# A change to a kernel

A Trainium2 kernel in Tile. Each change is traced through the code before it is run; then its result is given, and at the end why.

## The inputs

From the reference program:

~~~python
D_MODEL = 1024
BATCH = 1
SEQ = 256
DEPTH = 2
HEAD_DIM = 64
ROPE_DIM = HEAD_DIM // 4
ROPE_THETA = 500000.0
RMS_EPS = 1e-6
Q_BLOCK = 128
NEG_INF = -1e30
POS_BIG = 1e30
MOBA_HEADS = 6
MOBA_BLOCK = 256
MOBA_TOPK = 3
NSA_HEADS = 4
NSA_CMP_LEN = 32
NSA_CMP_STRIDE = 16
NSA_CMP_HIDDEN = 4 * HEAD_DIM
NSA_SLC_BLOCK = 64
NSA_SLC_TOPN = 16
NSA_WINDOW = 512
FOX_HEADS = 6
N_BRANCH = 3
MOBA_W = MOBA_HEADS * HEAD_DIM
NSA_W = NSA_HEADS * HEAD_DIM
FOX_W = FOX_HEADS * HEAD_DIM
IN_SPLITS = (MOBA_W,) * 4 + (NSA_W,) + (HEAD_DIM,) * 6 + (3 * NSA_HEADS, NSA_W) + (FOX_W,) * 3 + (FOX_HEADS, FOX_W, N_BRANCH * D_MODEL)
IN_COLS = sum(IN_SPLITS)
ATTN_SCALE = HEAD_DIM ** -0.5
kernel_name = "hybrid_moba_nsa_fox_gated"
_drawn_inputs = setup_inputs
def setup_inputs(seed: int = 0) -> dict:
    key = jax.random.key(seed)
    ks = jax.random.split(key, 16)
    f32 = jnp.float32
    def nrm(k, shape, scale):
        return jax.random.normal(k, shape, f32) * scale
    cmp_in = NSA_CMP_LEN * HEAD_DIM
    return {
        'x': nrm(ks[0], (BATCH, SEQ, D_MODEL), 1.0),
        'norm_g': 1.0 + nrm(ks[1], (DEPTH, D_MODEL), 0.02),
        'w_in': nrm(ks[2], (DEPTH, D_MODEL, IN_COLS), D_MODEL ** -0.5),
        'b_f': 3.0 + nrm(ks[3], (DEPTH, FOX_HEADS), 0.5),
        'b_gate': nrm(ks[4], (DEPTH, N_BRANCH * D_MODEL), 0.01),
        'moba_qk_g': 1.0 + nrm(ks[5], (DEPTH, 2, HEAD_DIM), 0.02),
        'nsa_q_g': 1.0 + nrm(ks[6], (DEPTH, HEAD_DIM), 0.02),
        'nsa_k_g': 1.0 + nrm(ks[7], (DEPTH, 3, HEAD_DIM), 0.02),
        'fox_qk_g': 1.0 + nrm(ks[8], (DEPTH, 2, HEAD_DIM), 0.02),
        'cmp_pe': nrm(ks[9], (DEPTH, 2, NSA_CMP_LEN, HEAD_DIM), 0.1),
        'cmp_w1': nrm(ks[10], (DEPTH, 2, cmp_in, NSA_CMP_HIDDEN), cmp_in ** -0.5),
        'cmp_w2': nrm(ks[11], (DEPTH, 2, NSA_CMP_HIDDEN, HEAD_DIM), NSA_CMP_HIDDEN ** -0.5),
        'w_up_moba': nrm(ks[12], (DEPTH, MOBA_W, D_MODEL), MOBA_W ** -0.5),
        'w_up_nsa': nrm(ks[13], (DEPTH, NSA_W, D_MODEL), NSA_W ** -0.5),
        'w_up_fox': nrm(ks[14], (DEPTH, FOX_W, D_MODEL), FOX_W ** -0.5),
        'w_out': nrm(ks[15], (DEPTH, D_MODEL, D_MODEL), D_MODEL ** -0.5),
    }
def setup_inputs(seed=0):
    import zlib
    import numpy as np
    out = dict(_drawn_inputs(seed))
    spreads = {}
    factors = {'norm_g': 6.865,
     'b_gate': 8.0,
     'moba_qk_g': 8.0,
     'nsa_q_g': 8.0,
     'nsa_k_g': 8.0,
     'fox_qk_g': 8.0,
     'cmp_pe': 4.179}
    for name, (base, spread) in spreads.items():
        noise = np.random.default_rng([zlib.crc32(name.encode()), seed]).standard_normal(out[name].shape)
        drawn = base * np.exp(spread * noise) if base else spread * noise
        out[name] = __import__('jax').numpy.asarray(drawn.astype(out[name].dtype))
    for name, factor in factors.items():
        out[name] = (out[name] * factor).astype(out[name].dtype)
    return out
~~~

## The kernel

This version passes the check below. Parts that the changes do not touch are left out, as marked.

~~~python
from contextlib import ExitStack
import numpy as np
import concourse.bass as bass
import concourse.tile as tile
from concourse import mybir
from concourse._compat import with_exitstack
F32 = mybir.dt.float32
F32R = mybir.dt.float32r
AF = mybir.ActivationFunctionType
ALU = mybir.AluOpType
AX = mybir.AxisListType
PSUM = bass.MemoryType.PSUM
S, D, L, HD = 256, 1024, 2, 64
KD = D // 128
NT = S // 128
# ... lines 16 to 18 left out
MH, NH, FH = 6, 4, 6
CL, CS, CH = 32, 16, 256
# ... lines 21 to 23 left out
C_MQ, C_MK, C_MV, C_MZ = 0, 384, 768, 1152
C_NQ, C_KW = 1536, 2048
C_FQ, C_FK, C_FV, C_FF = 2444, 2828, 3212, 3596
C_GL = 3986
K_TRI, K_MASK, K_CMASK, K_CM01 = 0, 128, 384, 448
K_COS, K_SIN, K_CROPE, K_SEL, K_E = 512, 544, 576, 608, 640
K_END = 648
def shape_tables():
# ... lines 32 to 45 left out
    for n in range(NT):
        r = slice(n * 128, n * 128 + 128)
# ... lines 48 to 54 left out
    for kv in range(2):
        for part in range(2):
            for j in range(NCMP):
                k[(kv * 2 + part) * 16 + j, K_SEL + kv * NCMP + j] = 1.0
    for h in range(FH):
        k[h::32, K_E + h] = 1.0
    return np.eye(128, dtype=np.float32), k
@with_exitstack
def trunk(ctx, tc, x, norm_g, w_in, b_f, b_gate, moba_qk_g, nsa_q_g, nsa_k_g, fox_qk_g,
          cmp_pe, cmp_w1, cmp_w2, w_up_moba, w_up_nsa, w_up_fox, w_out, ident_d, tabs_d, out):
    nc = tc.nc
    V, A, G, T = nc.vector, nc.scalar, nc.gpsimd, nc.tensor
    HEADS, LAG_S, LAG_P = 2, 3.0, 1.2
    ctx.enter_context(tc.manual_schedule(engines={mybir.EngineType.PE}))
# ... lines 69 to 75 stand in the diff
    pacc = ctx.enter_context(tc.tile_pool(name="pacc", bufs=4, space=PSUM))
    pat = ctx.enter_context(tc.tile_pool(name="pat", bufs=3, space=PSUM))
    po = ctx.enter_context(tc.tile_pool(name="po", bufs=1, space=PSUM))
    ident = const.tile([128, 128], F32, name="ident")
    nc.scalar.dma_start(ident, ident_d)
    xs = []
    for t in range(NT):
        xt = const.tile([128, D], F32, name=f"x{t}")
        nc.sync.dma_start(xt, x[0, t * 128:(t + 1) * 128, :])
        xs.append(xt)
    rows = const.tile([L * KD, 128], F32, name="rows")
    nc.scalar.dma_start(rows, norm_g.rearrange("l (k p) -> (l k) p", p=128))
    tabs = const.tile([128, K_END], F32, name="tabs")
# ... lines 89 to 91 left out
    bfb = const.tile([128, L, FH], F32, name="bfb")
    per = const.tile([CL, L, 2, HD], F32, name="per")
# ... lines 94 to 97 left out
    peT = const.tile([128, L, CL], F32, name="peT")
    ngc = const.tile([128, 16], F32, name="ngc")
    selr = const.tile([128, FH], F32R, name="selr")
# ... lines 101 to 105 left out
    def small_loads():
        nc.scalar.dma_start(tabs, tabs_d)
        for r0, src, n in ((0, moba_qk_g, 4), (4, nsa_q_g, 2), (6, nsa_k_g, 6), (12, fox_qk_g, 4)):
            nc.scalar.dma_start(grow[r0:r0 + n], bcast(src, 0, (HD, n), (0, 2), (1, HD)))
            nc.scalar.dma_start(gbc[:, r0:r0 + n, :], bcast(src, 0, (0, 128), (HD, n), (1, 16)))
        nc.scalar.dma_start(ncg, bcast(nsa_k_g, 0, (0, 16), (3 * HD, L), (1, HD)))
        nc.scalar.dma_start(bfb, bcast(b_f, 0, (0, 128), (FH, L), (1, FH)))
        nc.scalar.dma_start(per, cmp_pe.rearrange("l v i d -> i l v d"))
        nc.scalar.dma_start(w2s, cmp_w2.rearrange("l v (c p) d -> p l v c d", p=128))
    def gain_row(key, l):
        base, step = {"mq": (0, 2), "mk": (1, 2), "nq": (4, 1), "nc": (6, 3), "ns": (7, 3),
                      "nw": (8, 3), "fq": (12, 2), "fk": (13, 2)}[key]
        return base + l * step
    def first_consts():
        pg = pat.tile([128, 512], F32, name="at")
        T.transpose(pg[:, 0:16], rows, ident[0:16, 0:16])
        V.tensor_copy(ngc, pg[:, 0:16])
    def late_consts():
        V.memset(ones1, 1.0)
        G.memset(zer, 0.0)
        pg = pat.tile([128, 512], F32, name="at")
        T.transpose(pg[:, 0:16], grow.rearrange("p a d -> p (a d)"), ident[0:16, 0:16])
        for l in range(L):
            T.transpose(pg[:, 32 + l * 32:64 + l * 32],
                        per[:, l].rearrange("p v d -> p (v d)"), ident[0:CL, 0:CL])
        V.tensor_copy(gcol, pg[:, 0:16])
# ... lines 132 to 138 stand in the diff
    def after(i, others):
        for o in others:
            tc.add_manual_dep(i.ins, o.ins.name, nosync, reason="one table set after the other")
    clock = [0.0]
    running, waiting = [], []
    def unit(gen, deps=(), lag=1.5, limit=None):
        u = {"gen": gen, "deps": list(deps), "lag": lag, "limit": limit, "at": 0.0, "done": None}
        waiting.append(u)
        return u
# ... lines 148 to 153 left out
    def tick(us):
        clock[0] += us
        for u in list(running):
            if u["at"] <= clock[0]:
                advance(u)
        for u in list(waiting):
            if any(d["done"] is None or d["done"] + u["lag"] > clock[0] for d in u["deps"]):
                continue
            if u["limit"] and sum(r["limit"] is not None for r in running) >= u["limit"]:
                continue
            waiting.remove(u)
            running.append(u)
            advance(u)
    def finish(*us):
        while any(u["done"] is None for u in us):
            tick(0.25)
    AHEAD = 6
    tiles = []
    used = [0]
    def chunk(blocks, n):
        out_ = []
        for block in blocks:
            kk = max(b for _, b, _ in block)
            st = {"block": block, "n": n, "kk": kk}
            m = 1024 // n
            for k in range(0, kk, m):
                w_ = {"st": st, "k": k, "m": min(m, kk - k), "at": len(tiles)}
                tiles.append(w_)
                out_ += [(w_, i) for i in range(w_["m"])]
        return out_
    def split(w_):
        st = w_["st"]
        n, kk = st["n"], st["kk"]
        if "t" not in st:
            st["t"] = wst.tile([128, 2048], F32, name="st")
            v = st["t"][:, 0:kk * n].rearrange("p (k n) -> p k n", n=n)
            for a, b, src in st["block"]:
                if isinstance(src, tuple):
                    for r, s_ in src:
                        nc.sync.dma_start(v[r, a:b], s_)
                else:
                    nc.sync.dma_start(v[:, a:b], src)
        c = w_["m"] * n
        sv = st["t"][:, w_["k"] * n:w_["k"] * n + c]
        wh = wsp.tile([128, 1024], F32R, name="wh")
        wl = wsp.tile([128, 1024], F32R, name="wl")
        w_["h"], w_["l"] = wh[:, 0:c], wl[:, 0:c]
        A.activation(w_["h"], sv, AF.Copy)
        V.tensor_tensor(w_["l"], sv, w_["h"].bitcast(F32), op=ALU.subtract)
    def part(p):
        w_, i = p
        while used[0] < min(w_["at"] + AHEAD, len(tiles)):
            split(tiles[used[0]])
            used[0] += 1
        n = w_["st"]["n"]
        return w_["h"][:, i * n:(i + 1) * n], w_["l"][:, i * n:(i + 1) * n]
    def rows_of(w, k0, k1, c0, n):
        return w[k0 * 128:k1 * 128, c0:c0 + n].rearrange("(k p) n -> p k n", p=128)
    def cols(w, c0, n):
        return chunk([[(0, 4, rows_of(w, 0, 4, c0, n))], [(0, 4, rows_of(w, 4, 8, c0, n))]], n)
    def mm3(ps, sh, sl, wh, wl, first, last):
        T.matmul(ps, sh, wh, start=first, stop=False)
        T.matmul(ps, sh, wl, start=False, stop=False)
# ... lines 217 to 228 stand in the diff
        def tile_(nm):
            a = sm.tile([128, 16], F32, name=nm)[0:shape[0]]
            if len(shape) == 3:
                return a.rearrange("p (a b) -> p a b", a=shape[1])[:, :, 0:shape[2]]
            return a[:, 0:shape[1]]
        v, y, a = tile_("rs_v"), tile_("rs_y"), tile_("rs_a")
        V.tensor_scalar(v, src, mul, EPS, op0=ALU.mult, op1=ALU.add)
        after(A.activation(y, v, AF.Ln), pre)
        A.activation(y, y, AF.Exp, scale=-0.5)
        V.scalar_tensor_tensor(a, v, -0.5, y, op0=ALU.mult, op1=ALU.mult)
        V.tensor_tensor(a, a, y, op=ALU.mult)
        V.scalar_tensor_tensor(dst, a, 1.5, y, op0=ALU.add, op1=ALU.mult)
    def new_T():
        return [(pgs.tile([128, KD, 128], F32R, name="hT", tag="page"),
                 pgs.tile([128, KD, 128], F32R, name="lT", tag="page")) for _ in range(NT)]
    def transpose_split(dst, k0, blocks, gains=None):
        n = len(blocks)
        h, lo = dst[0][:, k0:k0 + n, :], dst[1][:, k0:k0 + n, :]
        ps = pat.tile([128, 512], F32, name="at")
        p3 = ps[:, 0:n * 128].rearrange("p (k c) -> p k c", k=n)
# ... lines 249 to 255 stand in the diff
        V.tensor_tensor(lo, p3, h.bitcast(F32), op=ALU.subtract)
    def blocks_of(a, k0, n):
        return [a[:, k * 128:(k + 1) * 128] for k in range(k0, k0 + n)]
    state = {"sigs": []}
    def layer(l):
        w = w_in[l]
        sh = {}
        exps, sigs = [], []
        def begin():
            sh["pre"] = A.preload_act_table_set("natural_log_exp_and_others")
            after(sh["pre"], state["sigs"])
            sh["om"] = [pgs.tile([128, D], F32, name=f"om{i}", tag="page") for i in range(NT)]
            sh["ssq"] = sm.tile([128, NT], F32, name="ssq")
# ... lines 269 to 282 stand in the diff
            sh["rtab"] = {}
            for key in ("nq", "ns", "nw", "mq", "mk"):
                g = gbc[:, gain_row(key, l), :]
                rt = lay.tile([128, NT, 2, 16], F32, name="rtab_" + key)
                cv = tabs[:, K_COS:K_COS + 32].rearrange("p (t c) -> p t c", t=NT)
                sv = tabs[:, K_SIN:K_SIN + 32].rearrange("p (t c) -> p t c", t=NT)
                G.tensor_tensor(rt[:, :, 0, :], cv, g[:, None, 0:16].to_broadcast([128, NT, 16]), op=ALU.mult)
                G.tensor_tensor(rt[:, :, 1, 0:8], sv[:, :, 0:8],
                                g[:, None, 8:16].to_broadcast([128, NT, 8]), op=ALU.mult)
                G.tensor_tensor(rt[:, :, 1, 8:16], sv[:, :, 8:16],
                                g[:, None, 0:8].to_broadcast([128, NT, 8]), op=ALU.mult)
                sh["rtab"][key] = rt
# ... lines 295 to 301 stand in the diff
            rr = sm.tile([128, NT, 8], F32, name="rr")[:, :, 0:nh]
            rsqrt(rr, ss[:, :, 0:nh], 1.0 / HD, (128, NT, nh))
            V.tensor_tensor(rr, rr, sh["r"][:, :, None].to_broadcast([128, NT, nh]), op=ALU.mult)
            return rr
        def rope(q, key, t, nh):
            tab = sh["rtab"][key]
            a = wk.tile([128, 6, 16], F32, name="rp_a")[:, 0:nh]
            b = wk.tile([128, 6, 16], F32, name="rp_b")[:, 0:nh]
            G.tensor_tensor(a, q[:, :, 0:16], tab[:, t, 0, :][:, None, :].to_broadcast([128, nh, 16]), op=ALU.mult)
            G.tensor_tensor(b[:, :, 0:8], q[:, :, 8:16],
                            tab[:, t, 1, 0:8][:, None, :].to_broadcast([128, nh, 8]), op=ALU.mult)
            G.tensor_tensor(b[:, :, 8:16], q[:, :, 0:8],
                            tab[:, t, 1, 8:16][:, None, :].to_broadcast([128, nh, 8]), op=ALU.mult)
            G.tensor_tensor(q[:, :, 0:16], a, b, op=ALU.add)
        def to_cols(q, dst, t, pairs, key):
            ps = pat.tile([128, 512], F32, name="at")
            p3 = ps[:, 0:pairs * 128].rearrange("p (k c) -> p k c", k=pairs)
            qf = q.rearrange("p h d -> p (h d)")
            for k in range(pairs):
                T.transpose(p3[:, k, :], qf[:, k * 128:(k + 1) * 128], ident)
            gr = gain_row(key, l)
            A.activation(dst[:, :, t * 128:(t + 1) * 128], p3, AF.Copy, scale=gcol[:, gr:gr + 1])
        def heads_scaled(ps, rr, col, nh, key):
# ... lines 325 to 333 left out
        def shared_scaled(ps, col, rr, i, key):
            res = []
            for t in range(NT):
                q = wk.tile([128, 6, HD], F32, name="qn", bufs=4)[:, 0:2]
                res.append(q)
# ... lines 339 to 344 left out
        def qk_post(key):
            ps = sh["ps_" + key]
# ... lines 347 to 351 left out
            yield 6.0
            for t in range(NT):
                to_cols(qs[t], sh["T_" + key], t, 3, key)
                yield 0.2
        def v_post(key):
            ps = sh["ps_" + key]
            sh[key] = pgs.tile([128, NT, 384], F32, name="v", tag="page")
            for t in range(NT):
                evac(ps, t, 0, 384, sh[key][:, t, :])
            yield 0
        def attend(qT, kTf, vf, h, bank, hb, rsum, bias=False):
            lo = (h % 2) * HD
            ps = pat.tile([128, 512], F32, name="at")
            p = wk.tile([128, 384], F32, name="p")
            pt = wk.tile([128, 384], F32, name="pt")
            keys = [(t, 128 * (t + 1), ps[:, t * 128:t * 128 + 128 * (t + 1)]) for t in range(NT)]
            for t, nk, sp in keys:
                qs = slice(t * 128, (t + 1) * 128)
                T.matmul(sp, qT[lo:lo + HD, h // 2, qs], kTf(lo)[:, 0:nk], start=True, stop=not bias)
                if bias:
                    r = slice(lo, lo + 38)
                    T.matmul(sp, selr[r, h:h + 1].to_broadcast([38, 128]), cneg[r, 0:nk], start=False, stop=False)
                    T.matmul(sp, cpos[r, qs], selr[r, h:h + 1].to_broadcast([38, nk]), start=False, stop=True)
            for t, nk, sp in keys:
                u = wk.tile([128, 256], F32, name="u")[:, 0:nk]
                nm = sm.tile([128, 1], F32, name="nm", bufs=4)
                V.tensor_tensor_reduce(out=u, in0=sp, in1=tabs[:, K_MASK + 256 - nk:K_MASK + 256],
                                       scale=-SCALE, scalar=BIG, op0=ALU.add, op1=ALU.min, accum_out=nm)
                exps.append(A.activation(p[:, t * 128:t * 128 + nk], u, AF.Exp, bias=nm, scale=-1.0,
                                         accum_out=rsum[:, t, hb:hb + 1]))
            yield LAG_S
            pts = pat.tile([128, 512], F32, name="at")
            for s in range(3):
                T.transpose(pts[:, s * 128:(s + 1) * 128], p[:, s * 128:(s + 1) * 128], ident)
            V.tensor_copy(pt, pts[:, 0:384])
            yield LAG_P
            T.matmul(bank[:, 0, hb, :], pt[:, 0:128], vf(0), start=True, stop=True)
            T.matmul(bank[:, 1, hb, :], pt[:, 128:256], vf(0), start=True, stop=False)
            T.matmul(bank[:, 1, hb, :], pt[:, 256:384], vf(1), start=False, stop=True)
        def new_bank(nh):
            b = po.tile([128, 512], F32, name="o")
            return b[:, 0:NT * nh * HD].rearrange("p (t h d) -> p t h d", t=NT, h=nh)
        def group(nh, head, close, deps):
            g = {}
            def run(i):
                if i == 0:
                    g["bank"] = new_bank(nh)
                    g["rsum"] = sm.tile([128, NT, 4], F32, name="rsum")[:, :, 0:nh]
                yield from head(i, g["bank"], g["rsum"])
                g["n"] = g.get("n", 0) + 1
                if g["n"] == nh:
                    close(g["bank"], g["rsum"])
            return [unit(run(i), deps, 1.5, HEADS) for i in range(nh)]
        def heads3(q, k, v, g, zc, bias, deps):
            def head(h3, bank, rsum):
                h = g * 3 + h3
                return attend(sh["T_" + q], lambda lo: sh["T_" + k][lo:lo + HD, h // 2, :],
                              lambda kt: sh[v][:, kt, h * HD:(h + 1) * HD], h, bank, h3, rsum, bias)
            def close(bank, rsum):
                V.reciprocal(rsum, rsum)
                for t in range(NT):
                    V.tensor_tensor(sh["om"][t][:, zc + g * 192:zc + g * 192 + 192].rearrange("p (h d) -> p h d", d=HD),
                                    bank[:, t], rsum[:, t, :, None].to_broadcast([128, 3, HD]), op=ALU.mult)
            return group(3, head, close, deps)
        def gated(bank, rsum, b, first=False):
            V.reciprocal(rsum, rsum)
            V.tensor_tensor(rsum, rsum, sh["ng"].rearrange("p t (h b) -> p t h b", b=3)[:, :, :, b], op=ALU.mult)
            for t in range(NT):
                o = sh["om"][t][:, 384:640].rearrange("p (h d) -> p h d", d=HD)
                g = rsum[:, t, :, None].to_broadcast([128, NH, HD])
# ... lines 422 to 428 stand in the diff
        def nsa_heads(b, v, deps):
            def head(h, bank, rsum):
                return attend(sh["nqT"], lambda lo: sh["kT2"][lo:lo + HD, b, :], lambda kt: sh[v][:, kt, :],
                              h, bank, h, rsum)
            return group(4, head, lambda bank, rsum: gated(bank, rsum, b + 1, b == 0), deps)
        def post_a():
            ps = sh["ps_a"]
            sh["nqT"] = lay.tile([128, 2, S], F32, name="nqT")
            sh["kT2"] = lay.tile([128, 2, S], F32, name="kT2")
            sh["kv"] = lay.tile([128, NT, 128], F32, name="kv")
            sh["vsl"] = lay.tile([128, NT, HD], F32, name="vsl")
            ss = new_ss()
            for t in range(NT):
                evac(ps, t, 256, 128, sh["kv"][:, t, :])
                sumsq(ss, ps, t, 0, 4)
                sumsq(ss, ps, t, 384, 1, h0=4)
                evac(ps, t, 448, HD, sh["vsl"][:, t, :])
            rr = head_factors(ss, 5)
            qs = heads_scaled(ps, rr, 0, 4, "nq")
            ks = shared_scaled(ps, 384, rr, 4, "ns")
            yield 7.0
# ... lines 450 to 455 left out
        def post_b():
# ... lines 457 to 465 left out
            ks = shared_scaled(ps, 0, head_factors(ss, 1), 0, "nw")
# ... lines 467 to 470 left out
            yield 5.0
            for t in range(NT):
                to_cols(ks[t], sh["kT2"][:, 1:2], t, 1, "nw")
                yield 0.2
        def cmp_tokens():
            Z = sh["Z"]
            yield 0
            ps = pat.tile([128, 512], F32, name="at")
            for t in range(NT):
                T.transpose(ps[:, t * 128:(t + 1) * 128], sh["kv"][:, t, :], ident)
            for v in range(2):
                zf = wk.tile([128, 16, 16], F32, name="zf", bufs=1)
                V.tensor_tensor(zf, ps[:, 0:S].rearrange("p (a b) -> p a b", b=16),
                                peT[:, l, v * 16:v * 16 + 16][:, None, :].to_broadcast([128, 16, 16]), op=ALU.add)
                for kv in range(2):
                    r = slice(kv * 64, kv * 64 + 64)
                    zh = Z[v][r, :, 2 * kv, :].rearrange("p o b -> p b o")
                    zl = Z[v][r, :, 2 * kv + 1, :].rearrange("p o b -> p b o")
                    A.activation(zh, zf[r], AF.Copy)
                    V.tensor_tensor(zl, zf[r], zh.bitcast(F32), op=ALU.subtract)
        def cmp_zeros():
            sh["Z"] = [pgs.tile([128, 16, 4, 16], F32R, name=f"Z{v}", tag="page") for v in range(2)]
# ... lines 493 to 517 stand in the diff
            yield 1.0
            ps = pat.tile([128, 512], F32, name="at")
            for c in range(2):
                T.matmul(ps[:, c * 32:c * 32 + 30], Us[0:63, c * 128:(c + 1) * 128],
                         tabs[0:63, K_SEL:K_SEL + 30], start=True, stop=True)
            hid = ps[:, 0:64].rearrange("p (c j) -> p c j", c=2)[:, :, 0:30]
            sg = sm.tile([128, 2, 30], F32, name="sg")
            hs = sm.tile([128, 2, 30], F32, name="hs")
            A.activation(sg, hid, AF.Exp, scale=-1.0)
            V.tensor_scalar(sg, sg, 1.0, None, op0=ALU.add)
            V.reciprocal(sg, sg)
            V.tensor_tensor(hs, hid, sg, op=ALU.mult)
            yield 3.0
            ps = pat.tile([128, 512], F32, name="at")
            for kv in range(2):
                for c in range(2):
                    T.matmul(ps[0:NCMP, kv * HD:(kv + 1) * HD], hs[:, c, kv * NCMP:(kv + 1) * NCMP],
                             w2s[:, l, kv, c, :], start=c == 0, stop=c == 1)
# ... lines 536 to 540 left out
            A.activation(vc, ps[0:NCMP, HD:2 * HD], AF.Copy)
            A.activation(jk, ps[0:NCMP, 0:HD], AF.Square, accum_out=ssc)
# ... lines 543 to 547 left out
            cr = tabs[0:NCMP, K_CROPE:K_CROPE + 32]
            G.tensor_tensor(ra, kc[:, :, 0:16], cr[:, None, 0:16].to_broadcast([NCMP, 2, 16]), op=ALU.mult)
            G.tensor_tensor(rb[:, :, 0:8], kc[:, :, 8:16], cr[:, None, 16:24].to_broadcast([NCMP, 2, 8]), op=ALU.mult)
            G.tensor_tensor(rb[:, :, 8:16], kc[:, :, 0:8], cr[:, None, 24:32].to_broadcast([NCMP, 2, 8]), op=ALU.mult)
            G.tensor_tensor(kc[:, :, 0:16], ra, rb, op=ALU.add)
            kcb = lay.tile([128, 2, 32], F32, name="kcb")
            vcb = lay.tile([128, 4, HD], F32, name="vcb")
            G.memset(kcb, 0.0)
            G.memset(vcb, 0.0)
            for h in range(4):
                A.activation(vcb[32 * h:32 * h + NCMP, h, :], vc, AF.Copy)
            yield 6.0
            ps = pat.tile([128, 512], F32, name="at")
            T.transpose(ps[:, 0:NCMP], kc.rearrange("p a d -> p (a d)"), ident[0:NCMP, 0:NCMP])
            for a in range(2):
                V.tensor_copy(kcb[a * 64:a * 64 + 64, a, 0:NCMP], ps[a * 64:a * 64 + 64, 0:NCMP])
            sh["kcb"], sh["vcb"] = kcb, vcb
        def cmp_heads():
            bank = new_bank(4)
            wc = lay.tile([128, NT, 4], F32, name="wc")
            for t in range(NT):
                ps = pat.tile([128, 512], F32, name="at")
                for hp in range(2):
                    T.matmul(ps[:, hp * 64:hp * 64 + 64], sh["nqT"][:, hp, t * 128:(t + 1) * 128],
                             sh["kcb"].rearrange("p a j -> p (a j)"), start=True, stop=True)
                s3 = ps[:, 0:128].rearrange("p (h j) -> p h j", j=32)
                uc = wk.tile([128, 4, 32], F32, name="uc")
                mc = sm.tile([128, 4], F32, name="mc")
                cm = tabs[:, K_CMASK + 32 * t:K_CMASK + 32 * t + 32]
                c1 = tabs[:, K_CM01 + 32 * t:K_CM01 + 32 * t + 32]
                V.tensor_tensor(uc, s3, cm[:, None, :].to_broadcast([128, 4, 32]), op=ALU.add)
                V.tensor_reduce(mc, uc, axis=AX.X, op=ALU.max)
                V.tensor_tensor(uc, uc, mc[:, :, None].to_broadcast([128, 4, 32]), op=ALU.subtract)
                exps.append(A.activation(uc, uc, AF.Exp, scale=SCALE))
                V.tensor_reduce(wc[:, t, :], uc, axis=AX.X, op=ALU.add)
                V.tensor_tensor(uc, uc, c1[:, None, :].to_broadcast([128, 4, 32]), op=ALU.mult)
                yield 3.0
                pt = pat.tile([128, 512], F32, name="at")
                T.transpose(pt[:, 0:128], uc.rearrange("p h j -> p (h j)"), ident)
                pc = wk.tile([128, 128], F32, name="pc")
                V.tensor_copy(pc, pt[:, 0:128])
                yield LAG_P
                T.matmul(bank[:, t].rearrange("p h d -> p (h d)"), pc, sh["vcb"].rearrange("p h d -> p (h d)"),
                         start=True, stop=True)
            gated(bank, wc, 0)
        def fz_post():
            ps = sh["ps_fz"]
            xf = sm.tile([128, NT, FH], F32, name="xf")
            mn = sm.tile([128, NT, FH], F32, name="mn")
            e = sm.tile([128, NT, FH], F32, name="e")
            d = sm.tile([128, NT, FH], F32, name="d")
            y = sm.tile([128, NT, FH], F32, name="y")
            for t in range(NT):
                V.scalar_tensor_tensor(xf[:, t, :], ps[t][:, 0:FH], sh["r"][:, t:t + 1], bfb[:, l, :],
# ... lines 602 to 604 left out
            exps.append(A.activation(e, e, AF.Exp))
            for t in range(NT):
                evac(ps, t, FH, 384, sh["z"][t][:, 640:1024])
# ... lines 608 to 617 left out
            yield 8.0
            ps = pat.tile([128, 512], F32, name="at")
            T.matmul(ps[0:FH, 0:128], y[:, 0, :], tri, start=True, stop=True)
            T.matmul(ps[0:FH, 128:256], y[:, 0, :], ones1, start=True, stop=False)
            T.matmul(ps[0:FH, 128:256], y[:, 1, :], tri, start=False, stop=True)
            cs = sm.tile([FH, S], F32, name="cs", bufs=1)
            A.activation(cs, ps[0:FH, 0:S], AF.Copy, scale=1.0 / SCALE)
            V.tensor_copy(cpos[0:FH], cs)
            hi = cpos[0:FH].bitcast(F32)
            for r in (0, 64):
                if r:
                    A.activation(cpos[r:r + FH], hi, AF.Copy)
                V.tensor_tensor(cpos[r + 32:r + 32 + FH], cs, hi, op=ALU.subtract)
                A.activation(cneg[r:r + FH], hi, AF.Copy, scale=-1.0)
                V.tensor_tensor(cneg[r + 32:r + 32 + FH], hi, cs, op=ALU.subtract)
# ... lines 633 to 639 stand in the diff
            b, n = divmod(c, 2)
            if c == 0:
                sh["gl"] = [[None] * 3 for _ in range(NT)]
            for t in range(NT):
                if n == 0:
                    sh["gl"][t][b] = pgs.tile([128, D], F32, name=f"gl{t}", tag="page")
                V.scalar_tensor_tensor(sh["gl"][t][b][:, n * 512:(n + 1) * 512], ps[t],
                                       sh["r"][:, t:t + 1], bg, op0=ALU.mult, op1=ALU.add)
        def gate_out(c):
# ... lines 649 to 655 stand in the diff
                after(i, exps)
                sigs.append(i)
                G.tensor_tensor(zc, zc, s_, op=ALU.mult)
                V.tensor_tensor(oc, oc, zc, op=ALU.mult)
            yield 5.0
            for t in range(NT):
                transpose_split(sh["oT"][t], c * 4, blocks_of(sh["om"][t], c * 4, 4))
                yield 0.2
        def gate_sig(b):
            for t in range(NT):
                i = A.activation(sh["gl"][t][b], sh["gl"][t][b], AF.Sigmoid)
                after(i, exps)
                sigs.append(i)
            yield 0
        def load_up(n):
            c = n * 512
            return chunk([
                [(0, 3, rows_of(w_up_moba[l], 0, 3, c, 512)), (3, 4, rows_of(w_up_nsa[l], 0, 1, c, 512))],
                [(0, 1, rows_of(w_up_nsa[l], 1, 2, c, 512)), (1, 4, rows_of(w_up_fox[l], 0, 3, c, 512))]], 512)
        def mm_up(n, parts):
            if n == 0:
                sh["mg"] = [pgs.tile([128, D], F32, name=f"mg{t}", tag="page") for t in range(NT)]
# ... lines 678 to 691 stand in the diff
            yield 3.0
            for t in range(NT):
                transpose_split(sh["mT"][t], n * 4, blocks_of(sh["mg"][t], n * 4, 4))
                yield 0.2
        def load_out():
            wo = w_out[l]
            return [chunk([[(0, 4, rows_of(wo, 4 * kh, 4 * kh + 4, n * 512, 512))]], 512)
                    for kh in range(2) for n in range(2)]
        def mm_out(parts, between):
            acc = [new_acc() for _ in range(2)]
            def steps(kh, n, t):
                for i in range(4):
                    h, lo = part(parts[kh * 2 + n][i])
                    k = kh * 4 + i
                    mm3(acc[n][t], sh["mT"][t][0][:, k, :], sh["mT"][t][1][:, k, :], h, lo, k == 0, k == KD - 1)
                    tick(3 * 0.215)
# ... lines 708 to 710 left out
            for t in range(NT):
                for n in range(2):
                    steps(1, n, t)
                    xn = xs[t][:, n * 512:(n + 1) * 512]
                    V.tensor_tensor(xn, xn, acc[n][t], op=ALU.add)
# ... lines 716 to 749 stand in the diff
                late_consts()
# ... lines 751 to 782 stand in the diff
            every = hs + h2 + [hc] + hm + hf
            for c in range(4):
                mm_gl(c, sh["gls"][c])
            finish(*every)
            g0, g1 = unit(gate_out(0)), unit(gate_out(1))
            unit(gate_sig(0))
            mm_gl(4, sh["gls"][4])
            unit(gate_sig(1))
            mm_gl(5, sh["gls"][5])
            unit(gate_sig(2))
            finish(g0, g1)
            mm_up(0, sh["ups"][0])
            m0 = unit(merged_T(0))
            mm_up(1, sh["ups"][1])
            m1 = unit(merged_T(1))
            finish(m0)
            state["sigs"] = sigs
            mm_out(sh["outs"], following)
            finish(m1)
        return {"queue": queue_loads, "begin": begin, "start": start, "run": run}
    layers = [layer(l) for l in range(L)]
    for ly in layers:
        ly["queue"]()
    first_consts()
    starts = []
# ... lines 808 to 814 stand in the diff
        now = list(starts)
        starts.clear()
        nxt = layers[l + 1] if l + 1 < L else None
        layers[l]["run"](now, lambda t: nxt and start(nxt, t))
_INS = ['x', 'norm_g', 'w_in', 'b_f', 'b_gate', 'moba_qk_g', 'nsa_q_g', 'nsa_k_g', 'fox_qk_g',
        'cmp_pe', 'cmp_w1', 'cmp_w2', 'w_up_moba', 'w_up_nsa', 'w_up_fox', 'w_out']
def kernel(**inputs):
    import concourse.bacc as bacc
    from concourse.bass_utils import run_bass_kernel_spmd
    ident, tabs = shape_tables()
    arrays = {n: np.ascontiguousarray(inputs[n]) for n in _INS}
    arrays["ident"] = ident
    arrays["tabs"] = tabs
    arrays = {f"in_{n}_dram": a for n, a in arrays.items()}
    nc = bacc.Bacc("TRN2", target_bir_lowering=False, num_devices=1)
    args = [nc.dram_tensor(n, a.shape, mybir.dt.from_np(a.dtype), kind="ExternalInput").ap()
            for n, a in arrays.items()]
    args.append(nc.dram_tensor("out_0_dram", (1, S, D), F32, kind="ExternalOutput").ap())
# ... lines 833 to 836 left out
~~~

## The check

Each version is built for the chip and then run in the instruction-level simulator with its race detector on. The run must end, and the outputs must be finite and agree with the reference within bounds. A version can fail by a data race, a semaphore race, a deadlock, NaN or inf, wrong values, a read of memory that it has not written, or a refusal by the build. The simulator fills memory that was never written with NaN and refuses most reads of bytes that still belong to an earlier tile. Tile gives a tile its slot at its first write; tiles of one tag take their slots in the order in which the code first writes them, while other ready work may be reordered; a deadlock over slots is found when the kernel is built.

## Change 1, to the kernel above

~~~diff
--- before.py
+++ after.py
@@ -69,7 +69,7 @@
     const = ctx.enter_context(tc.tile_pool(name="const", bufs=1))
     lay = ctx.enter_context(tc.tile_pool(name="lay", bufs=1))
     pgs = ctx.enter_context(tc.tile_pool(name="pgs", bufs=18))
-    wst = ctx.enter_context(tc.tile_pool(name="wst", bufs=2))
+    wst = ctx.enter_context(tc.tile_pool(name="wst", bufs=3))
     wsp = ctx.enter_context(tc.tile_pool(name="wsp", bufs=6))
     wk = ctx.enter_context(tc.tile_pool(name="wk", bufs=2))
     sm = ctx.enter_context(tc.tile_pool(name="sm", bufs=2))
@@ -132,7 +132,7 @@
         for s in (0, 64):
             V.memset(gcol[s:s + 16, 0:12], 1.0)
         V.tensor_copy(peT, pg[:, 32:96].rearrange("p (l i) -> p l i", l=L))
-        V.tensor_copy(selr, tabs[:, K_E:K_E + FH])
+        G.tensor_copy(selr, tabs[:, K_E:K_E + FH])
         G.tensor_copy(cpos, zer.to_broadcast([128, S]))
         G.tensor_copy(cneg, zer.to_broadcast([128, S]))
     nosync = mybir.DependencyInfo(mybir.DependencyClass.NoSync, mybir.DependencyReason.DATA)
@@ -217,12 +217,15 @@
         T.matmul(ps, sl, wh, start=False, stop=last)
     def new_acc():
         return [pacc.tile([128, 512], F32, name="acc") for _ in range(NT)]
-    def dense(ps, act, parts, n, ks=None, order=None):
-        ks = list(ks if ks is not None else range(len(parts)))
+    def dense(ps, act, parts, n, half=0, ks=None, order=None):
+        whole = ks is not None or len(parts) == KD
+        ks = list(ks) if ks is not None else [half * 4 + i for i in range(len(parts))]
         for i, t in order or [(i, t) for i in range(len(parts)) for t in range(NT)]:
             h, lo = part(parts[i])
             k = ks[i]
-            mm3(ps[t][:, 0:n], act[t][0][:, k, :], act[t][1][:, k, :], h, lo, i == 0, i == len(parts) - 1)
+            first = i == 0 if whole else k == 0
+            last = i == len(parts) - 1 if whole else k == KD - 1
+            mm3(ps[t][:, 0:n], act[t][0][:, k, :], act[t][1][:, k, :], h, lo, first, last)
             if order or t == NT - 1:
                 tick(3 * n * 0.00042 * (1 if order else NT))
     def rsqrt(dst, src, mul, shape, pre=()):
@@ -249,7 +252,7 @@
         for k in range(n):
             T.transpose(p3[:, k, :], blocks[k], ident)
         if gains is not None:
-            f = wk.tile([128, 4, 128], F32, name="spl")[:, 0:n]
+            f = wk.tile([128, 4, 128], F32, name="tmp", bufs=4)[:, 0:n]
             V.tensor_tensor(f, p3, gains[:, :, None].to_broadcast([128, n, 128]), op=ALU.mult)
             p3 = f
         A.activation(h, p3, AF.Copy)
@@ -269,14 +272,14 @@
             sh["hT"] = new_T()
             sh["z"] = [pgs.tile([128, D], F32, name=f"z{t}", tag="page") for t in range(NT)]
         def start(t):
-            if l:
-                yield 1.2
+            yield 1.2 if l else 0
             for g in range(2):
                 transpose_split(sh["hT"][t], g * 4, blocks_of(xs[t], g * 4, 4),
                                 ngc[:, l * KD + g * 4:l * KD + g * 4 + 4])
                 yield 0.1
-            A.activation(sh["om"][t], xs[t], AF.Square, accum_out=sh["ssq"][:, t:t + 1])
         def start_r():
+            for t in range(NT):
+                A.activation(sh["om"][t], xs[t], AF.Square, accum_out=sh["ssq"][:, t:t + 1])
             sh["r"] = lay.tile([128, NT], F32, name="rt")
             rsqrt(sh["r"], sh["ssq"], 1.0 / D, (128, NT), [sh["pre"]])
         def rope_tables():
@@ -295,7 +298,7 @@
         def evac(ps, t, col, n, dst):
             A.activation(dst, ps[t][:, col:col + n], AF.Copy, scale=sh["r"][:, t:t + 1])
         def sumsq(ss, ps, t, col, nh, h0=0):
-            sq = wk.tile([128, 384], F32, name="sq")[:, 0:nh * HD]
+            sq = wk.tile([128, 384], F32, name="sq", bufs=1)[:, 0:nh * HD]
             A.activation(sq, ps[t][:, col:col + nh * HD], AF.Square, scale=sh["r"][:, t:t + 1])
             V.tensor_reduce(ss[:, t, h0:h0 + nh], sq.rearrange("p (h d) -> p h d", d=HD), axis=AX.X, op=ALU.add)
         def head_factors(ss, nh):
@@ -422,7 +425,7 @@
                 if first:
                     V.tensor_tensor(o, bank[:, t], g, op=ALU.mult)
                 else:
-                    tmp = wk.tile([128, 512], F32, name="tmp", bufs=3)
+                    tmp = wk.tile([128, 512], F32, name="tmp", bufs=4)
                     o1 = tmp[:, 0:256].rearrange("p (h d) -> p h d", d=HD)
                     V.tensor_tensor(o1, bank[:, t], g, op=ALU.mult)
                     G.tensor_tensor(o, o, o1, op=ALU.add)
@@ -493,25 +496,24 @@
             for z_ in sh["Z"]:
                 for r, k in ((slice(0, 64), 2), (slice(64, 128), 0)):
                     G.tensor_copy(z_[r, :, k:k + 2, :], zer[r][:, :, None, None].to_broadcast([64, 16, 2, 16]))
-        def load_w1():
-            blocks = []
-            for i in range(4):
-                src = tuple((slice(kv * 64, kv * 64 + 64),
-                             cmp_w1[l, kv, i * 8 * HD:(i + 1) * 8 * HD, :].rearrange("(i d) n -> d i n", d=HD))
-                            for kv in range(2))
-                blocks.append([(0, 8, src)])
-            return chunk(blocks, CH)
-        def mm_w1(parts):
-            sh["U"] = pacc.tile([128, 512], F32, name="acc")
+        def load_w1(i):
+            src = tuple((slice(kv * 64, kv * 64 + 64),
+                         cmp_w1[l, kv, i * 8 * HD:(i + 1) * 8 * HD, :].rearrange("(i d) n -> d i n", d=HD))
+                        for kv in range(2))
+            return chunk([[(0, 8, src)]], CH)
+        def mm_w1(b, ps):
+            if b == 0:
+                sh["U"] = po.tile([128, 512], F32, name="o")
             U = sh["U"][0:63, 0:CH]
-            for i in range(CL):
-                h, lo = part(parts[i])
+            for q in range(8):
+                i = b * 8 + q
+                h, lo = part(ps[q])
                 c, j = divmod(i, 16)
                 st = sh["Z"][c][:, j].rearrange("p k b -> p (k b)")[:, c:c + 63]
                 T.matmul(U, st, h, start=i == 0, stop=False)
                 T.matmul(U, st, lo, start=False, stop=i == CL - 1)
-                if i % 4 == 3:
-                    tick(8 * 0.125)
+                if q % 4 == 3:
+                    tick(8 * 0.11)
         def cmp_post():
             Us = wk.tile([64, CH], F32, name="zf", bufs=1)
             A.activation(Us[0:63], sh["U"][0:63, 0:CH], AF.Copy)
@@ -633,7 +635,7 @@
         def load_gl(c):
             return cols(w, C_GL + c * 512, 512)
         def mm_gl(c, parts):
-            bg = wk.tile([128, 512], F32, name="tmp", bufs=3)
+            bg = wk.tile([128, 512], F32, name="tmp", bufs=4)
             nc.sync.dma_start(bg, bcast(b_gate, l * 3 * D + c * 512, (0, 128), (1, 512)))
             ps = new_acc()
             dense(ps, sh["hT"], parts, 512)
@@ -649,7 +651,7 @@
             if c == 0:
                 sh["oT"] = new_T()
             for t in range(NT):
-                s_ = wk.tile([128, 512], F32, name="tmp", bufs=3)
+                s_ = wk.tile([128, 512], F32, name="tmp", bufs=4)
                 zc = sh["z"][t][:, c * 512:(c + 1) * 512]
                 oc = sh["om"][t][:, c * 512:(c + 1) * 512]
                 i = A.activation(s_, zc, AF.Sigmoid)
@@ -678,14 +680,14 @@
                 sh["mT"] = new_T()
             for b, (k0, k1) in enumerate(((0, 3), (3, 5), (5, 8))):
                 ps = new_acc()
-                dense(ps, sh["oT"], parts[k0:k1], 512, range(k0, k1))
+                dense(ps, sh["oT"], parts[k0:k1], 512, ks=range(k0, k1))
                 for t in range(NT):
                     g = sh["gl"][t][b][:, n * 512:(n + 1) * 512]
                     m = sh["mg"][t][:, n * 512:(n + 1) * 512]
                     if b == 0:
                         V.tensor_tensor(m, ps[t], g, op=ALU.mult)
                     else:
-                        tmp = wk.tile([128, 512], F32, name="tmp", bufs=3)
+                        tmp = wk.tile([128, 512], F32, name="tmp", bufs=4)
                         V.tensor_tensor(tmp, ps[t], g, op=ALU.mult)
                         (G if b == 1 else V).tensor_tensor(m, m, tmp, op=ALU.add)
         def merged_T(n):
@@ -716,34 +718,42 @@
                     if l == L - 1:
                         nc.sync.dma_start(out[0, t * 128:(t + 1) * 128, n * 512:(n + 1) * 512], xn)
                 between(t)
-        def proj(name, c0, n):
-            parts = cols(w, c0, n)
-            def mm(starts=None):
-                ps = sh["ps_" + name] = new_acc()
-                if starts is None:
-                    dense(ps, sh["hT"], parts, n)
+        parts = {}
+        PROJ = {"a": (C_NQ, 512), "b": (C_KW, 396), "mq": (C_MQ, 384), "mk": (C_MK, 384), "mv": (C_MV, 384),
+                "mz": (C_MZ, 384), "fq": (C_FQ, 384), "fk": (C_FK, 384), "fv": (C_FV, 384), "fz": (C_FF, 390)}
+        ORDER = ["a0", "a1", "mv0", "mv1", "w0", "b0", "w1", "b1", "w2", "mq0", "w3", "mq1", "mz0", "mz1",
+                 "mk0", "mk1", "fv0", "fv1", "fq0", "fq1", "fz0", "fz1", "fk0", "fk1"]
+        def queue_loads():
+            for o in ORDER:
+                name, b = o[:-1], int(o[-1])
+                if name == "w":
+                    parts[o] = load_w1(b)
                 else:
-                    for t in range(NT):
-                        finish(starts[t])
-                        dense(ps, sh["hT"], parts, n, order=[(i, t) for i in range(KD)])
-            return mm
-        def z_post():
-            for t in range(NT):
-                evac(sh["ps_mz"], t, 0, 384, sh["z"][t][:, 0:384])
-            yield 0
-        mm = {}
-        def queue_loads():
-            for name, c0, n in (("a", C_NQ, 512), ("mv", C_MV, 384), ("b", C_KW, 396)):
-                mm[name] = proj(name, c0, n)
-            sh["w1"] = load_w1()
-            for name, c0, n in (("mq", C_MQ, 384), ("mz", C_MZ, 384), ("mk", C_MK, 384),
-                                ("fv", C_FV, 384), ("fq", C_FQ, 384), ("fz", C_FF, 390), ("fk", C_FK, 384)):
-                mm[name] = proj(name, c0, n)
+                    c0, n = PROJ[name]
+                    parts[o] = chunk([[(0, 4, rows_of(w, 4 * b, 4 * b + 4, c0, n))]], n)
             sh["gls"] = [load_gl(c) for c in range(6)]
             sh["ups"] = [load_up(n) for n in range(2)]
             sh["outs"] = load_out()
+        def mm(o, starts=None):
+            name = o[:-1]
+            if name == "w":
+                return mm_w1(int(o[-1]), parts[o])
+            n, h = PROJ[name][1], int(o[-1])
+            if h == 0:
+                sh["ps_" + name] = new_acc()
+            dense(sh["ps_" + name], sh["hT"], parts[o], n, h)
+        def mm_first(starts):
+            ps = sh["ps_a"] = new_acc()
+            for t in range(NT):
+                finish(starts[t])
+                for h in range(2):
+                    dense(ps, sh["hT"], parts[f"a{h}"], 512, h, order=[(i, t) for i in range(4)])
+        def z_post():
+            for t in range(NT):
+                evac(sh["ps_mz"], t, 0, 384, sh["z"][t][:, 0:384])
+            yield 0
         def run(starts, following):
-            mm["a"](starts)
+            mm_first(starts)
             start_r()
             if l == 0:
                 small_loads()
@@ -751,32 +761,41 @@
             rope_tables()
             cmp_zeros()
             ua = unit(post_a())
-            mm["mv"]()
+            mm("mv0")
+            uz = unit(cmp_tokens(), [ua])
+            mm("mv1")
             uv = unit(v_post("mv"))
-            uz = unit(cmp_tokens(), [ua])
-            mm["b"]()
+            finish(uz)
+            for o in ("w0", "b0", "w1", "b1"):
+                mm(o)
             ub = unit(post_b())
-            finish(uz)
-            mm_w1(sh["w1"])
+            for o in ("w2", "mq0", "w3"):
+                mm(o)
             uc = unit(cmp_post())
-            hs = nsa_heads(0, "vsl", [ua])
-            mm["mq"]()
+            mm("mq1")
             uq = unit(qk_post("mq"))
+            hs = nsa_heads(0, "vsl", [ua, uc])
             h2 = nsa_heads(1, "vw", [ua, ub] + hs)
-            mm["mz"]()
+            mm("mz0")
+            mm("mz1")
             unit(z_post())
             hc = unit(cmp_heads(), [uc, ua] + hs, 1.5, HEADS)
-            mm["mk"]()
+            mm("mk0")
+            mm("mk1")
             uk = unit(qk_post("mk"))
             hm = heads3("mq", "mk", "mv", 0, 0, False, [uq, uk, uv])
             hm += heads3("mq", "mk", "mv", 1, 0, False, [uq, uk, uv])
-            mm["fv"]()
+            mm("fv0")
+            mm("fv1")
             uv = unit(v_post("fv"))
-            mm["fq"]()
+            mm("fq0")
+            mm("fq1")
             uq = unit(qk_post("fq"))
-            mm["fz"]()
+            mm("fz0")
+            mm("fz1")
             uf = unit(fz_post())
-            mm["fk"]()
+            mm("fk0")
+            mm("fk1")
             uk = unit(qk_post("fk"))
             hf = heads3("fq", "fk", "fv", 0, 640, True, [uq, uk, uv, uf])
             hf += heads3("fq", "fk", "fv", 1, 640, True, [uq, uk, uv, uf])
@@ -808,7 +827,7 @@
     def start(ly, t):
         if t == 0:
             ly["begin"]()
-        starts.append(unit(ly["start"](t)))
+        starts.append(unit(ly["start"](t), starts[-1:], 0.0))
     for t in range(NT):
         start(layers[0], t)
     for l in range(L):
~~~

### Trace

1. The hunks in order:
- `wst` goes from 2 to 3 buffers of 8192 bytes.
- `selr` is copied on GpSimd.
- `dense` gains `half`.
- Tag `spl` becomes `tmp`, with 4 buffers at every use.
- `start` always yields first, and the Squares move to `start_r`.
- `sq` has 1 buffer.
- `load_w1` and `mm_w1` go in four pieces, and `U` moves from `pacc` to `po` tag `o`.
- `mm_up` passes `ks=` by name.
- Loads follow `ORDER`, and `mm_first` replaces `proj`.
- `run` is reordered, and `hs` now depends on `uc`.
- `start` units are chained.

2. Space. Growth is 8192 + 2048 − 4096 − 1536 = 4608 bytes per partition.
- Visible pools: `pgs` 73728, `wst` 24576, `wsp` 49152, `wk` about 28672, visible `const` about 13.2 KB, visible `lay` about 9 KB, `sm` a few KB.
- That is near 201000 against about 212992 bytes. Several tiles are in left-out lines, so the total cannot be formed. Nothing printed shows an overflow.

3. `G.tensor_copy(selr, ...)`: both operands are in SBUF, so GpSimd may do it. `tabs` is written by `small_loads`, called before `late_consts`. Closed.

4. `dense` flags.
- `mm("b0")`: `len(parts)` is 4, `whole` is False, `ks` is 0..3, and start is set only at k=0. `b1`: `ks` is 4..7, and stop is set at k=7.
- `mm_first`, t=0: a0 then a1 give k=0..7 into bank 0, then the same for t=1.
- `mm_up` passes `ks`, so `whole` is True and `i == 0` starts the group. `mm_gl` has 8 parts and is whole.
- `U` starts at i=0 and stops at i=31. Matmuls to other banks come between, and the first-matmul clear covers only its own bank and quadrants, as the Trainium skill's PSUM page states. Closed.

5. Weight order. `ORDER` is a, mv, w0, b0, w1, b1, w2, mq0, w3, mq1, mz, mk, fv, fq, fz, fk. The `mm` calls follow exactly that. In `mm_first`, a1's last tile has `at` 3, so 9 tiles are split in code while tile 0 is read again for t=1. Tile 6 waits for those reads, and PE needs nothing from tile 6 before them. Closed.

6. Starts. `starts[-1:]` is empty for t=0 because `starts.clear()` runs before the next layer's starts. The unit for t=1 waits on t=0, and `finish` keeps ticking until it is done. `ssq` columns are written in `start_r` before `rsqrt`. `om` is fully written there as scratch and overwritten later. Closed.

7. `tmp` as `f`: 4×128 floats is 512, the same 2048 bytes. It is read by `A.activation(h, p3, ...)` and by the subtract into `lo`, so it is freed soon. Closed.

8. `po` has `bufs=1`. Can `U` collide with a head bank? `U` is first written at w0. Its reader, the `Us` copy, is at the start of `cmp_post`. `hs` depends on `uc`, `h2` and `hc` depend on `hs`, and `hm` comes later still. Banks are therefore written after `U` is read. That closes, but delaying `hs` shifts every later head, so the clock needs running.

9. `po` again: do two banks ever interleave on PE? PE is under `manual_schedule`, so it keeps code order. `cmp_heads` writes its bank twice, at t=0 and t=1, with `yield 3.0` and `yield LAG_P` between. If another group's first bank write is coded between them, that write needs the slot. The slot is freed only after `gated(bank, wc, 0)`, which needs the t=1 matmul behind it on PE.

10. Clock before the change, from the end of `a`. Lines 148 to 153 are left out; a yield is taken as a delay before the next advance.
- Ticks are 0.97 per k at n=384.
- mv ends at 7.7, b at 15.7, w1 at 23.7.
- `hs` pairs run 24.7–30.5 and 30.5–36.3. `h2` pairs run 38.2–44 and 44–49.8.
- `hc` starts at 49.8 and writes its bank near 55.5 and 61.3.
- mk ends at 47, so `uk` finishes near 56. `hm[0]` starts after 57.5 and writes its bank after 62. The old order just separates them.

11. Clock after the change.
- mv ends at 7.7, and `finish(uz)` ends near 10.7 (call it T0).
- w0, b0, w1, b1 take 11.5. w2, mq0, w3 take 7.4, giving T0+18.9.
- `uc` starts at T0+19.9 and passes its yields 1.0, 3.0, 6.0 on ticks at about 21.8, 25.7 and 32.4, where it is done.
- `hs[0]` and `hs[1]` start at the first tick past 33.9, which is 34.4, and end at 40.2. `hs[2]` and `hs[3]` end near 46.
- mk ended at 38.3. `uk` starts at 39.2, passes `yield 6.0` and is done near 48.
- `h2[0]` and `h2[1]` start near 47.9 and end at 53.7. `h2[2]` and `h2[3]` then run together and end near 59.6, during fz.

12. At that tick both limited slots free together. The first two units still waiting are `hc` and `hm[0]`. `hm[0]` needs `uq`, the mv `uv` and `uk`; all are done, the latest about 11 units earlier. Both start in the same tick, `hc` first.

13. They advance in step: both yield 3.0 (`LAG_S` is 3.0 too), both transpose, both yield `LAG_P`.
- Next tick, `hc`: `T.matmul(bank[:, t]...)` for t=0 takes the only `o` slot. It then issues the t=1 scores and yields 3.0.
- Same tick, `hm[0]`: `T.matmul(bank[:, 0, hb, :], ...)` is the first write of a second `o` tile.
- The t=1 bank matmul of `hc` is coded about four units later on PE.

14. The wait is a cycle. `hm[0]`'s matmul waits for the release of `hc`'s bank. That release waits for `gated`, which waits for the t=1 matmul, which sits behind `hm[0]`'s matmul in PE order. No second slot exists.

15. Does the left-out code loosen this? Extra yields in `cmp_post` only move `hs` and `hc` later, which makes `hm` more surely ready. The four `h2` heads go in pairs, so `hc` pairs with `hm[0]`. The margin of about 11 units is larger than any plausible tick error.

16. Forecast: the interleaved use of the single `po` bank by `cmp_heads` and the first MoBA head should be found as a slot deadlock when the kernel is built. A space overflow is the lesser risk. No race or wrong value was found in the other hunks.

Verdict before the run: it deadlocks (chance of passing: 14 in 100).

### Result

The version deadlocked.

~~~text
DeadlockException: Deadlock detected!
Tile vcb_3575 (needed by I-3577, InstMemset from kernel.py::558) is waiting for a slot of tag 'vcb' (without tag= or offset=, a tile's tag is its name) of pool 'lay' (bufs=1); all of that tag's slots are held by vcb_891.
Tile o_1484 (needed by I-1617, InstMatmult from kernel.py::391) is waiting for a slot of tag 'o' (without tag= or offset=, a tile's tag is its name) of pool 'po' (bufs=1); all of that tag's slots are held by o_1471.
Tile wh_1651 (needed by I-1653, InstActivation from kernel.py::201) is waiting for a slot of tag 'wh' (without tag= or offset=, a tile's tag is its name) of pool 'wsp' (bufs=6); all of that tag's slots are held by wh_1415, wh_1441, wh_1501, wh_1524, wh_1589, wh_1633.
Tile st_1959 (needed by I-1960, InstDMACopy from kernel.py::195) is waiting for a slot of tag 'st' (without tag= or offset=, a tile's tag is its name) of pool 'wst' (bufs=3); all of that tag's slots are held by st_1649, st_1773, st_1857.
If the tiles on a line above must be live at the same time, raise bufs= for their tag or give some of them another tag.
  line 852, in kernel: with tile.TileContext(nc) as tc:
~~~

## Trying a fix

Steps 13 and 14 found it: `o_1484`, wanted by `hm[0]`'s first bank matmul (I-1617, line 391), waits for `o_1471`, the bank of `hc`, in `po` with `bufs=1`. The repair must order MoBA, and likewise FoX, heads after `hc`, since `PSUM` has no spare bank.

~~~diff
--- before.py
+++ after.py
@@ -784,6 +784,6 @@
             mm("mk1")
             uk = unit(qk_post("mk"))
-            hm = heads3("mq", "mk", "mv", 0, 0, False, [uq, uk, uv])
-            hm += heads3("mq", "mk", "mv", 1, 0, False, [uq, uk, uv])
+            hm = heads3("mq", "mk", "mv", 0, 0, False, [uq, uk, uv, hc])
+            hm += heads3("mq", "mk", "mv", 1, 0, False, [uq, uk, uv, hc])
             mm("fv0")
             mm("fv1")
@@ -798,6 +798,6 @@
             mm("fk1")
             uk = unit(qk_post("fk"))
-            hf = heads3("fq", "fk", "fv", 0, 640, True, [uq, uk, uv, uf])
-            hf += heads3("fq", "fk", "fv", 1, 640, True, [uq, uk, uv, uf])
+            hf = heads3("fq", "fk", "fv", 0, 640, True, [uq, uk, uv, uf, hc])
+            hf += heads3("fq", "fk", "fv", 1, 640, True, [uq, uk, uv, uf, hc])
             every = hs + h2 + [hc] + hm + hf
             for c in range(4):
~~~

`hc` is done only after `gated` is coded, so no later group's bank matmul can stand between its two bank writes. Afterwards `hm` heads start in pairs, and the third head closes its bank before the fourth writes. No tile is added. The remaining risk is a second slot cycle or wrong value that the first fault hid, above all in the left-out lines. Chance of passing: 85 in 100.

The patched version passed the check.

The run confirms that ordering the MoBA and FoX heads after `hc` lets the build finish and the outputs agree; the patched version was not run on a chip. The patch cures the fault and gives up `hm[0]` running beside `hc`. The `hf` edge was not tested alone. That `hc` counts as done only after `gated` rests on left-out lines 148 to 153. Coding both bank matmuls of `cmp_heads` after its last yield, with no other group's bank matmuls on both sides of them, is another place to mend, so the "must" of the try is too strong. By the clock the `hf` edge is not needed: `hc` is done near T0+71, while the FoX `uk` starts only after fk ends near T0+69 and then has its `yield 6.0`. That estimate rests on the same left-out lines as step 11.

## Why change 1 failed

The deciding rule follows from Tile's slots and the code: when `manual_schedule` keeps PE in code order, PE may not write a tile of a one-slot tag on both sides of its first write of another tile of that tag. In the passing kernel only timing protected `cmp_heads`, because `hm` waited on a late `uk`. The new order of `run`, in which `hs` is queued only after mq1 and also depends on `uc`, delayed `hc` against `uk` until `hm[0]` was ready beside it. The other tags in the message, `vcb`, `wh` and `st`, were likely consequences.

On a chip. The build stops while the instructions are being ordered, so no program exists and nothing reaches a chip.

The trace in hindsight. Steps 9, 12, 13 and 14 decided it, and they hold. One number in step 13 is loose: "about four units" adds the two yields alone, and on the ticks the t=1 bank matmul comes nearer five or six units later, as the 55.5 and 61.3 of step 10 show. The cycle is not weakened by that.

Recounted: growth 4608 bytes, w0 to b1 11.5, the next three 7.4, mk end T0+38.3, margin 59.6 − 48, about 11.6. All stand.

Steps 10, 11 and 15 rest on left-out lines (the advance code and the post bodies). Step 8's "`hm` comes later still" holds by queue order and clock; in the failing version `hm` lists no dependency on `hs`. The patched version gives it one through `hc`.

The space doubt of steps 2 and 16 is settled: the patched version keeps the same pool sizes and passed. It also keeps `U` in `po`.

To carry over. When a change moves the start of cooperatively scheduled units that share a one-slot PSUM tag on an engine kept in code order, check whether any unit yields between its first and last write of that tile, and rerun the clock for which units now start together.
